# A change to a kernel

A Trainium2 kernel in raw Bass. Each change is traced through the code before it is run; then its result is given, and at the end why.

## The inputs

From the reference program:

~~~python
D_MODEL = 1024
BATCH = 1
SEQ = 256
DEPTH = 2
N_A_LAYERS = DEPTH // 2
N_B_LAYERS = DEPTH - N_A_LAYERS
LRU_WIDTH = D_MODEL
LRU_HEADS = 8
LRU_BLOCK = LRU_WIDTH // LRU_HEADS
CONV_WIDTH = 4
LRU_C = 8.0
ATTN_HEADS = 16
ATTN_HEAD_DIM = 64
ATTN_WIDTH = ATTN_HEADS * ATTN_HEAD_DIM
Q_BLOCK = 128
PEER_HEADS = 8
PEER_NKEYS = 128
PEER_EXPERTS = PEER_NKEYS * PEER_NKEYS
PEER_TOPK = 16
PEER_QDIM = 256
PEER_HALF = PEER_QDIM // 2
PEER_CHUNK = 128
PLE_DIM = 256
EPS = 1e-6
DEPTH_2 = 1
D_ATTN = D_MODEL // 2
HEAD_DIM_A = 64
N_HEADS_A = D_ATTN // HEAD_DIM_A
DILATED_PAIRS = ((128, 1), (512, 4), (2048, 16))
D_REC = D_MODEL - D_ATTN
HGRN_EXPAND = 128
N_HEADS_R = D_REC // HGRN_EXPAND
HEAD_DIM_R = D_REC // N_HEADS_R
HGRN_CHUNK = 32
D_FORGET = N_HEADS_R * HGRN_EXPAND
D_IN = 3 * D_ATTN + 2 * D_FORGET + 2 * D_REC
N_EXPERTS = 32
TOP_K = 4
D_FF = D_MODEL
SWIGLU_LIMIT = 7.0
SWIGLU_ALPHA = 1.702
MOE_BLOCK = 128
_drawn_inputs = setup_inputs
def setup_inputs(seed=0):
    out = dict(first_inputs(seed))
    for name, value in second_inputs(seed + 1).items():
        if name != "x":
            out[name + "_2"] = value
    return out
def setup_inputs(seed=0):
    import zlib
    import numpy as np
    out = dict(_drawn_inputs(seed))
    spreads = {}
    factors = {'a_b_r': 5.425,
     'a_b_i': 5.209,
     'norm_ffn': 2.799,
     'norm_ple': 4.641,
     'hgrn_lb_2': 3.028,
     'hgrn_norm_w_2': 2.674,
     'g_post_ffn_2': 3.97,
     'b_router_2': 2.669,
     'b_gu_2': 8.0,
     'b_down_2': 8.0}
    for name, (base, spread) in spreads.items():
        noise = np.random.default_rng([zlib.crc32(name.encode()), seed]).standard_normal(out[name].shape)
        drawn = base * np.exp(spread * noise) if base else spread * noise
        out[name] = __import__('jax').numpy.asarray(drawn.astype(out[name].dtype))
    for name, factor in factors.items():
        out[name] = (out[name] * factor).astype(out[name].dtype)
    return out
~~~

## The kernel

This version passes the check below. Parts that the changes do not touch are left out, as marked.

~~~python
from contextlib import ExitStack
import numpy as np
import concourse.bass as bass
from concourse import mybir
F32 = mybir.dt.float32
# ... lines 6 to 11 stand in the diff
P = 128
T = 256
TT = T // P
D = 1024
KC = D // P
# ... lines 17 to 21 left out
E2 = 32
# ... lines 23 to 28 left out
ROW = 2 * D
PAIRS = PH * TT
X_BANK, OUT_BANK = (4, 2), (6, 0)
HALF = P // 2
# ... lines 33 to 56 left out
CAP = 32
BLOCKS = E2 + T * 4 // CAP
HALVES = 12
DOWN = HALVES - KC
WIDE = BLOCKS + 2
def stream_plan():
    first, ends, engine, nth = {}, [], [], []
    count = {"A": 0, "D": 0}
# ... lines 65 to 107 left out
    one = np.ones((P, P), np.float32)
# ... lines 109 to 128 left out
def build(nc, d):
# ... lines 130 to 135 left out
    with ExitStack() as ctx:
# ... lines 137 to 142 left out
        def region(at, *shape):
            n = int(np.prod(shape))
            v = big[:, at:at + n]
            if len(shape) == 2:
                return v.rearrange("p (a b) -> p a b", a=shape[0])
            if len(shape) == 3:
                return v.rearrange("p (a b c) -> p a b c", a=shape[0], b=shape[1])
            return v
# ... lines 151 to 153 left out
        ident = small[:, 0:P]
# ... lines 155 to 180 left out
        psum = ctx.enter_context(nc.psum_tensor("psum", [P, 8, 512], F32))
        def V8(name):
            return vecs[:, V[name], :]
        hs = region(0, TT, D)
        uv_more = sb("uv_more", [P, ROW])
        uv = [region(ROW * r, ROW) for r in range(10)] + [region(22528, ROW), uv_more[:]]
        gdiag = sb("gdiag", [P, DIAGS, HALF])
        x_more = sb("x_more", [P, D])
# ... lines 189 to 195 left out
        gate_sb = region(2048, TT, D)
        ple_t = region(4096, TT, D)
        proj_w = region(24576, 2, D)
        pT = region(26624, 2, T)
        gate0 = region(27136, D)
        first = region(28672, 1, D)
# ... lines 202 to 204 left out
        v_sb = region(8192, TT, D)
# ... lines 206 to 211 left out
        row_f = region(29696, D)
        row_m, row_g = uv_more[:, 0:D], uv_more[:, D:2 * D]
        row_s, row_o = keys[:, 0:D], keys[:, D:2 * D]
# ... lines 215 to 223 left out
        crossed = [region(28672, D), region(2048, D)]
# ... lines 225 to 233 left out
        ylow = region(16384, TT, D)
# ... lines 235 to 238 left out
        sq = region(2048, TT, D)
# ... lines 240 to 248 left out
        states = region(14336, 4, 4, P)
        blast = region(31744, 4, 8)
        decay = region(31776, 4, 8)
        ysb = region(18432, TT, D)
        wring = [region(at, 2048) for at in (22528, 24576, 26624, 28672, 30720, 4096, 6144, 8192)] + [
            ring[:, r // 2, (r % 2) * 2048:(r % 2 + 1) * 2048] for r in range(4)]
        bdn = region(10240, 512)
        gT4 = region(10752, P)
        tk4 = region(10880, TT, 8)
        low = region(10896, TT)
        kept = region(10900, TT, E2)
        every = region(10964, TT, E2)
        G4 = region(11028, 4, E2)
        wr = region(11264, KC, E2)
        br = region(11520, E2)
        rank = region(11552, TT, E2)
        member = region(11616, TT, E2)
        G = region(11680, TT, E2)
        logit_bias = scratch[:, 0:E2]
# ... lines 268 to 270 left out
        nb = region(15616, BLOCKS)
        nth = region(15680, BLOCKS)
        rs = region(15744, BLOCKS)
        sel = region(15808, BLOCKS)
        rankB = region(15872, TT, WIDE)
        blocks = region(12176, 1).bitcast(I32)
        cell = region(12178, 2).bitcast(I32)
# ... lines 278 to 294 stand in the diff
        rankT = region(20480, T)
        gT = region(20736, T)
        GB = region(16096, TT, WIDE)
        loaded = [sem(f"half_loaded{i}") for i in range(2 * RING)]
        uv_loaded = [sem(f"uv_loaded{r}") for r in range(ROWS)]
        keys_loaded = sem("keys_loaded")
        x_kept, crossed_ready = sem("x_kept"), sem("crossed_ready")
# ... lines 302 to 329 left out
        moe_loaded, logits_done, gexp2_in, gexp2_out, g_ready, gT_done, gT_ready, act_ready, sig_ready = [
# ... lines 331 to 344 left out
        turn_done, actT_taken, sgt_done, sgt_taken, out_taken, moe_done = [sem(f"moe_{n}") for n in (
            "act_turned", "act_taken", "sg_turned", "sg_taken", "out_taken", "done")]
        member_ready = sem("moe_member")
        rankT_done, out_square, acc_square = sem("moe_ranks_turned"), sem("out_square"), sem("acc_square")
# ... lines 349 to 357 left out
        def _(sp):
# ... lines 359 to 419 left out
            for r in range(KC):
                sp.dma_start(wring[r], w[0, r]).then_inc(w_loaded[r], 16)
            for s in range(2):
                sp.wait_ge(tile_done, ENDS[FIRST["mix_out"] + s])
                for r in range(KC + 2 * s, KC + 2 * s + 2):
                    sp.dma_start(wring[r], w[0, r]).then_inc(w_loaded[r], 16)
            sp.wait_ge(lasts_ready, 1)
            for e in range(1, E2):
                last = sp.value_load(lasts[0:1, e:e + 1], min_val=0, max_val=BLOCKS - 2)
                for r in range(KC):
                    sp.wait_ge(up_free, last * KC + (r + 1))
                    sp.dma_start(wring[r], w[e, r]).then_inc(w_loaded[r], 16)
                for j in range(DOWN):
                    sp.wait_ge(down_free, last * DOWN + (j + 1))
                    sp.dma_start(wring[KC + j], w[e, KC + j]).then_inc(w_loaded[KC + j], 16)
            for t in range(TT):
                sp.wait_ge(y_ready, t + 1)
                sp.dma_start(d["out"][0, t * P:(t + 1) * P, :], hs[:, t, :]).then_inc(out_stored, 16)
            sp.wait_ge(out_stored, 16 * TT)
        @block.tensor
        def _(pe):
# ... lines 441 to 500 left out
            def condition_aside(s, bank):
                for k in range(KC):
# ... lines 503 to 506 left out
                    mm = pe.matmul(psum[g, bank, :], cond[:, k, :], side[1][r][:, k % 4, :], start=(k < 4), stop=(k >= 4),
                                   skip_group_check=True)
# ... lines 509 to 692 left out
            def suffix(g):
                pe.wait_ge(lm_ready, 2 if g < 2 else 4)
                for a in range(4 * g, 4 * g + 4):
# ... lines 696 to 699 left out
                    pe.matmul(z, tri, lm[g][:, a % 4, :], start=False, stop=True, skip_group_check=True).then_inc(
# ... lines 701 to 767 left out
            def chunk(c):
# ... lines 769 to 774 left out
                for a in range(REC_HEADS):
                    r = slice(CHUNK * (c % 4), CHUNK * (c % 4) + CHUNK)
# ... lines 777 to 779 left out
            def rec_out(t):
                pe.wait_ge(state_ready, 16 * t + 12)
                for a in range(REC_HEADS):
                    o = psum[:, 6 + t, a * P:(a + 1) * P]
                    pe.matmul(o, am[:, a, t, :], vr[:, t, a * P:(a + 1) * P], start=True, stop=False,
                              skip_group_check=True)
                    for j in range(4):
                        n = 4 * t + j
                        if n:
                            mm = pe.matmul(psum[CHUNK * j:CHUNK * (j + 1), 6 + t, a * P:(a + 1) * P],
                                           qe[:, a, n * CHUNK:(n + 1) * CHUNK], states[:, n % 4, a, :],
                                           start=False, stop=(j == 3), skip_group_check=True)
# ... lines 792 to 807 left out
            def dil_scores(a):
                if a >= 2:
                    pe.wait_ge(da_in, a - 1)
                r = slice(64 * (a % 2), 64 * (a % 2) + 64)
# ... lines 812 to 820 left out
            for a in range(DIL_HEADS):
# ... lines 822 to 824 left out
                for j in range(3):
                    mm = pe.transpose(psum[:, 6, j * P:(j + 1) * P], em[:, a % 2, j * P:(j + 1) * P], ident)
# ... lines 827 to 831 left out
                c = slice(a * 64, a * 64 + 64)
# ... lines 833 to 842 left out
            def turn_half(t, b):
                pe.wait_ge(hs_ready, 17 + t + t * b)
                for k in range(4):
                    c = (4 * b + k) * P
                    mm = pe.transpose(psum[:, 4 + 2 * t + b, k * P:(k + 1) * P], h[:, t, c:c + P], ident)
# ... lines 848 to 854 stand in the diff
                pe.matmul(psum[:, m % 3, 0:E2], shift_f[:, k:k + 1].to_broadcast([P, P]), wr[:, k, :],
                          start=(k == 0), stop=False)
# ... lines 857 to 860 left out
            def gather():
                for t in range(TT):
                    for c in range(4):
                        mm = pe.matmul(psum[CAP * c:CAP * (c + 1), 2, 0:256], S[:, t, :], hs[:, t, c * 256:(c + 1) * 256],
                                       start=(t == 0), stop=(t == TT - 1), skip_group_check=True)
                mm.then_inc(gather_done, 1)
            def turn_rows():
                for b in range(2):
                    mm = pe.transpose(psum[:, 2, 256 + b * P:256 + (b + 1) * P], xg[:, b * P:(b + 1) * P], ident)
                mm.then_inc(xg_turned, 1)
            for t in range(TT):
# ... lines 872 to 874 left out
                for k in range(KC):
                    mm = pe.matmul(psum[:, 3, t * E2:(t + 1) * E2], xT[:, k, t * P:(t + 1) * P], wr[:, k, :],
# ... lines 877 to 889 stand in the diff
                                   wring[k][:, g * 512:(g + 1) * 512],
                                   start=(k == 0), stop=(k == KC - 1), skip_group_check=True)
# ... lines 892 to 900 stand in the diff
                mm.then_inc(turn_done, 1)
            def turn_gates():
                for t in range(TT):
                    mm = pe.transpose(psum[:, 1, 256 + t * P:256 + (t + 1) * P], SG[:, t].rearrange("p a b -> p (a b)"),
                                      ident)
# ... lines 906 to 916 stand in the diff
            pe.wait_ge(member_ready, 1)
            strict, ones = late[:, C_MASK:C_MASK + P], late[:, C_ONES:C_ONES + P]
            for t in range(TT):
                mm = pe.matmul(psum[0:E2, 0, 0:BLOCKS], member[:, t], ones[:, 0:BLOCKS], start=(t == 0), stop=(t == 1))
# ... lines 921 to 925 left out
            pe.matmul(psum[0:E2, 0, 64:64 + BLOCKS], strict[0:E2, 0:E2], nb[0:E2, :], start=True, stop=True)
# ... lines 927 to 929 left out
            gather()
            for t in range(TT):
                mm = pe.transpose(psum[0:E2, 1, t * P:(t + 1) * P], rank[:, t, :], ident)
            mm.then_inc(rankT_done, 1)
            pe.wait_ge(g_ready, 1)
            pe.transpose(psum[:, 0, 0:P], G4.rearrange("p a b -> p (a b)"), ident)
            pe.transpose(psum[0:E2, 0, P:2 * P], G[:, 1, :], ident).then_inc(gT_done, 1)
            n = pe.value_load(blocks[0:1, 0:1], min_val=E2, max_val=BLOCKS - 1)
            pe.wait_ge(xg_taken, 1)
            turn_rows()
            pe.wait_ge(sel_ready, 1)
            pe.wait_ge(gT_ready, 1)
            for t in range(TT):
                o = psum[:, 3, 192 + t * BLOCKS:192 + (t + 1) * BLOCKS]
                pe.matmul(o, rankT[0:E2, t * P:(t + 1) * P], sel[0:E2, :], start=True, stop=False)
                pe.matmul(o, ones[0:E2, :], rs[0:E2, :], start=False, stop=True)
                pe.matmul(psum[:, 3, 192 + (2 + t) * BLOCKS:192 + (3 + t) * BLOCKS], gT[0:E2, t * P:(t + 1) * P],
                          sel[0:E2, :], start=True, stop=True)
            pe.matmul(psum[:, 3, 448:448 + BLOCKS], ident4[0:E2].rearrange("p a b -> p (a b)"), sel[0:E2, :],
                      start=True, stop=True)
            pe.matmul(psum[0:1, 3, 0:BLOCKS], late[0:E2, C_ECOL:C_ECOL + 1], sel[0:E2, :],
                      start=True, stop=True).then_inc(tables_done, 1)
# ... lines 952 to 961 left out
            with pe.Fori(0, n - 1) as i:
# ... lines 963 to 965 left out
                    pe.wait_ge(up_here, i * KC + (KC + k + 1))
                    gate_up(k)
# ... lines 968 to 975 stand in the diff
                pe.wait_ge(actT_taken, i + 1)
                turn_gates()
                for j in range(DOWN):
                    pe.wait_ge(down_here, i * DOWN + (j + 1))
                    down(j)
                pe.wait_ge(E_ready, i + 2)
                for k in range(4, KC):
                    pe.wait_ge(up_here, i * KC + (KC + k + 1))
                    gate_up(k)
                    if k == 4:
# ... lines 986 to 996 stand in the diff
            for j in range(DOWN):
                pe.wait_ge(w_loaded[KC + j], E2 * 16)
                down(j)
            for t in range(TT):
                for c in range(2):
# ... lines 1002 to 1008 stand in the diff
        def _(act):
            act.dma_start(small[:], d["small"]).then_inc(small_loaded, 16)
# ... lines 1011 to 1020 left out
            def take_row(n, row, half, bank=3):
                act.wait_ge(row_done, n + 1)
                act.activation(row[:, half * 512:(half + 1) * 512], psum[:, bank, :], ACT.Copy).then_inc(row_taken, 1)
# ... lines 1024 to 1030 left out
            for g in range(4):
                act.activation(xb[:, 2 * g:2 * g + 2, 3:3 + T], two(tile_in(m + g)), ACT.Copy).then_inc(act_took, 1)
# ... lines 1033 to 1054 left out
            def peer(l, i):
# ... lines 1056 to 1060 left out
                def batch(at, size=BATCH):
                    nth_batch = len(BATCHES) * l + BATCH_ENDS[at + size - 1]
                    cols = slice(at, at + size)
# ... lines 1064 to 1068 left out
                    for n in range(at, at + size):
                        if n >= DIAGS:
                            act.wait_ge(v_done, PICKS * l + n - DIAGS + 1)
                        act.activation(gdiag[:, n % DIAGS, :], ident2, ACT.Copy,
                                       scale=gated[:, n:n + 1]).then_inc(gdiag_ready, 1)
                def keep_x(t):
                    act.wait_ge(x_back, TT * l + t + 1)
                    act.activation(x_rows[t].rearrange("p (a b) -> p a b", a=2), psum[:, X_BANK[t]:X_BANK[t] + 2, :],
                                   ACT.Copy).then_inc(x_kept, 1)
                def cross(t, q):
                    act.wait_ge(v_done, PICKS * l + (PICKS // TT, PICKS - len(LASTS))[t])
                    r, o = slice(HALF * q, HALF * (q + 1)), slice(HALF * (1 - q), HALF * (2 - q))
                    act.activation(crossed[t][o].rearrange("p (a b) -> p a b", a=2),
                                   psum[r, X_BANK[t]:X_BANK[t] + 2, :], ACT.Copy).then_inc(crossed_ready, 1)
                m = tile0(f"peer_q{l}")
                for part, (t, blocks) in enumerate(FIRST_HEADS):
                    f, n = slice(blocks[0], blocks[-1] + 1), len(blocks)
                    act.activation(qT[:, f, t * P:(t + 1) * P],
                                   tile_in(m + 2 * part)[:, 0:n * P].rearrange("p (a b) -> p a b", a=n),
                                   ACT.Copy).then_inc(act_took, 1)
                    act.activation(scores[:, t, f, :],
                                   tile_in(m + 2 * part + 1)[:, 0:n * P].rearrange("p (a b) -> p a b", a=n),
                                   ACT.Copy).then_inc(act_took, 1)
                keep_x(0)
                exponents(0)
                for s in range(1, 4):
                    m = tile0(f"peer_q{l}") + 4 * s + 2
                    for g in range(2):
                        if s == 3:
                            batch((12, 16)[g])
                        act.activation(qT[:, 4 * s + 2 * g:4 * s + 2 * g + 2, :], two(tile_in(m + g)),
                                       ACT.Copy).then_inc(act_took, 1)
                        if s == 2 and g == 0:
                            batch(4)
                    for t in range(TT):
                        act.activation(scores[:, t, 4 * s:4 * s + 4, :],
                                       tile_in(m + 2 + t).rearrange("p (a b) -> p a b", a=4), ACT.Copy).then_inc(act_took, 1)
# ... lines 1106 to 1139 left out
            def take_aside(s, bank):
# ... lines 1141 to 1143 left out
                act.activation(mod_rows[:, s % 2, :], psum[:, bank, :], ACT.Copy).then_inc(cond_took, 1)
# ... lines 1145 to 1165 left out
            def take_features(g):
                o = (kT, qbT)[g // 2 % 2][:, 4 * (g // 4) + 2 * (g % 2):4 * (g // 4) + 2 * (g % 2) + 2, :]
                act.activation(o, two(tile_in(m + g)), ACT.Copy).then_inc(act_took, 1)
            def take_values(g):
                act.activation(v_sb[:, g % 2, g // 2 * 512:g // 2 * 512 + 512], tile_in(m + 8 + g),
                               ACT.Copy).then_inc(act_took, 1)
# ... lines 1172 to 1203 left out
            for c in range(HEADS // 2):
                act.wait_ge(o_done, c + 1)
                act.activation(oT[:, c, :], psum[:, 4 + c % 4, 0:256], ACT.Copy).then_inc(o_taken, 1)
# ... lines 1207 to 1222 left out
            for g in range(2):
                act.activation(vr[:, g, :], tile_in(m + 4 + g), ACT.Copy).then_inc(act_took, 1)
            def take_keys(a):
                act.wait_ge(kdt_done, a + 1)
                act.activation(kdt[:, a], two(psum[:, 4, 0:T]), ACT.Copy).then_inc(kdt_taken, 1)
            for g in range(2):
                take_keys(2 * g)
                act.activation(kaT[:, 2 * g:2 * g + 2, :], two(tile_in(m + 6 + g)), ACT.Copy).then_inc(act_took, 1)
                take_keys(2 * g + 1)
            for g in range(2):
                act.activation(qaT[:, 2 * g:2 * g + 2, :], two(tile_in(m + 8 + g)), ACT.Copy).then_inc(act_took, 1)
            for g in range(2):
                act.activation(va[:, g, :], tile_in(m + 10 + g), ACT.Copy).then_inc(act_took, 1)
# ... lines 1236 to 1246 left out
            for a in range(DIL_HEADS):
                act.wait_ge(da_turned, a + 1)
                act.activation(pmT[:, a % 2, :], psum[:, 6, 0:384], ACT.Copy).then_inc(da_copied, 1)
                if a + 2 < DIL_HEADS:
                    dil_exp(a + 2)
                take_row(2 + a, (row_m, row_g, row_s, row_o)[a // 2], a % 2)
# ... lines 1253 to 1255 left out
            act.activation(hs[:, 0, 0:512], tile_in(m), ACT.Square, accum_out=ss4[:, 0:1]).then_inc(out_square, 1)
            act.activation(hs[:, 1, 0:512], tile_in(m + 1), ACT.Square, accum_out=ss4[:, 1:2]).then_inc(out_square, 1)
            act.activation(hs[:, 0, 512:1024], tile_in(m + 2), ACT.Square, accum_out=ss4[:, 2:3]).then_inc(out_square, 1)
            root(16, 0)
            root(17, 0)
            act.activation(hs[:, 1, 512:1024], tile_in(m + 3), ACT.Square, accum_out=ss4[:, 3:4]).then_inc(out_square, 1)
            root(18, 1)
            def take_half(t, b):
                act.wait_ge(turned, 32 + 2 * t + b + 1)
                for k in range(4 * b, 4 * b + 4):
                    j = act.activation(xT[:, k, t * P:(t + 1) * P], psum[:, 4 + 2 * t + b, (k % 4) * P:(k % 4 + 1) * P],
                                       ACT.Copy, scale=gf[:, k:k + 1])
# ... lines 1268 to 1271 left out
            act.activation(logit_bias, psum[:, (m + 1) % 3, 0:E2], ACT.Copy).then_inc(row_taken, 1)
            root(19, 1)
            take_half(1, 0)
            act.wait_ge(gexp2_in, 1)
# ... lines 1276 to 1282 stand in the diff
            def take_rows():
                act.activation(xgT.rearrange("p a b c -> p (a b c)"), psum[:, 2, 256:512], ACT.Copy).then_inc(x_taken, 1)
            act.wait_ge(gather_done, 1)
            take_gathered()
            act.wait_ge(gT_done, 1)
            act.activation(gT[0:E2, :], psum[0:E2, 0, 0:T], ACT.Copy)
            act.activation(gT4, psum[:, 0, 0:P], ACT.Copy).then_inc(gT_ready, 1)
            act.wait_ge(xg_turned, 1)
            take_rows()
            act.wait_ge(cell_ready, 1)
            n = act.value_load(blocks[0:1, 0:1], min_val=E2, max_val=BLOCKS - 1)
            act.wait_ge(gather_done, 2)
            take_gathered()
            act.wait_ge(xg_turned, 2)
            take_rows()
            with act.Fori(0, n - 1) as i:
                act.wait_ge(gate_ready, i + 1)
                act.activation(sig, g1, ACT.Sigmoid, scale=1.702).then_inc(sig_ready, 1)
                act.wait_ge(gather_done, i + 3)
                take_gathered()
# ... lines 1303 to 1309 stand in the diff
            act.activation(sig, g1, ACT.Sigmoid, scale=1.702).then_inc(sig_ready, 1)
# ... lines 1311 to 1317 stand in the diff
                               accum_out=ss[:, t:t + 1]).then_inc(acc_square, 1)
            roots(10)
        @block.vector
        def _(dve):
            def tile_in(m, plus=0):
# ... lines 1323 to 1326 left out
            def wide(v, n):
                return v.unsqueeze(2).to_broadcast([P, v.shape[1], n])
            def square(t, src, spare=None):
                dve.tensor_tensor_reduce(out=hs[:, t, :] if spare is None else spare, in0=src, in1=src, scale=1.0,
# ... lines 1331 to 1333 left out
            def variance(t):
                dve.tensor_scalar(ms[:, t:t + 1], ss[:, t:t + 1], 1.0 / D, EPS, ALU.mult, ALU.add).then_inc(var_ready, 1)
# ... lines 1336 to 1339 left out
            def scaled(t, out=hs):
# ... lines 1341 to 1345 left out
            def gains(i, gain, gain2=None, shift=None, tiles=(0, 1), banks=None):
                for t in tiles:
                    for b in range(2):
                        dve.wait_ge(turned, 4 * i + 2 * t + b + 1)
                        x = psum[:, (4 + 2 * t if banks is None else banks) + b, :].rearrange("p (a b) -> p a b", a=4)
                        k = slice(4 * b, 4 * b + 4)
# ... lines 1352 to 1466 left out
            def peer(l, i):
# ... lines 1468 to 1484 left out
                def topk(p):
# ... lines 1486 to 1502 left out
                    dve.tensor_scalar(gexp[:, p * TOPK:(p + 1) * TOPK], cv[:], cv[:, 0:1], None,
                                      ALU.subtract).then_inc(gexp_in, 1)
# ... lines 1505 to 1664 left out
            def weighted(first_head):
                for a in range(first_head, first_head + 8):
                    dve.wait_ge(suffix_done, a + 1)
                    dve.tensor_tensor(w_sb[:, a, :], w_sb[:, a, :], psum[:, 4 + a % 4, 0:384],
                                      ALU.subtract).then_inc(aexp_in, 1)
# ... lines 1670 to 1681 left out
            dve.tensor_tensor(tiny[:, 2, 0:4], V8("lb")[:, 0:4], V8("lb")[:, 4:8], ALU.subtract).then_inc(lb_in, 1)
# ... lines 1683 to 1768 left out
            def counted(a):
                y = em[:, a % 2, :]
                dve.wait_ge(da_exp, a + 1)
                for t, c in ((0, slice(0, 128)), (1, slice(128, 384))):
# ... lines 1773 to 1781 left out
            def dil_squares(part):
                c = slice(256 * part, 256 * part + 256)
# ... lines 1784 to 1820 left out
                dve.tensor_tensor(y, y, wide(hst[:, 8 + 8 * t:16 + 8 * t], 64), ALU.mult).then_inc(hs_ready, 1)
            gains(7, V8("mix_norm"))
# ... lines 1823 to 1839 stand in the diff
                    dve.drain()
                    variance(t)
                    inverse(16 + 2 * t, t)
                    if t == 0:
                        dve.scalar_tensor_tensor(h[:, t, :], ysb[:, t, :], rstd[:, t:t + 1], h[:, t, :], ALU.mult,
                                                 ALU.add).then_inc(hs_ready, 1)
                    else:
                        for half in range(2):
                            o = slice(half * 512, (half + 1) * 512)
                            dve.scalar_tensor_tensor(h[:, t, o], ysb[:, t, o], rstd[:, t:t + 1], h[:, t, o], ALU.mult,
# ... lines 1850 to 1858 left out
                    dve.scalar_tensor_tensor(hs[:, t, :], h[:, t, :], rstd[:, t:t + 1], row_g, ALU.mult, ALU.mult)
            dve.drain()
            dve.tensor_tensor(hs[:, 0, :], hs[:, 0, :], row_s, ALU.add)
# ... lines 1862 to 1872 left out
            dve.tensor_scalar(low.unsqueeze(2), top[:, :, 0:1], -1.0, None, ALU.mult)
# ... lines 1874 to 1879 left out
            dve.tensor_tensor(hs[:, 1, :], hs[:, 1, :], row_s, ALU.add)
            counts = psum[0:E2, 0, 0:BLOCKS]
            dve.wait_ge(tables_done, 1)
            dve.tensor_scalar(nb[0:E2, :], counts, CAP + 0.5, 1.0, ALU.is_gt, ALU.add)
            dve.drain()
            for k in range(2, T // CAP):
                dve.scalar_tensor_tensor(nb[0:E2, :], counts, CAP * k + 0.5, nb[0:E2, :], ALU.is_gt, ALU.add)
# ... lines 1887 to 1894 left out
            for t in range(TT):
                dve.tensor_scalar(S[:, t, :], iota[:, 0:CAP], rank[:, t, 0:1], None, ALU.is_equal)
            dve.drain().then_inc(first_ready, 1)
            dve.wait_ge(tables_done, 3)
            dve.tensor_tensor(nth[0:E2, :], iota[0:E2, 0:BLOCKS], psum[0:E2, 0, 64:64 + BLOCKS], ALU.subtract)
# ... lines 1900 to 1903 left out
            for t in range(TT):
                dve.tensor_tensor_reduce(out=G[:, t, :], in0=every[:, t, :], in1=member[:, t, :], scale=1.0, scalar=0.0,
# ... lines 1906 to 1908 left out
            dve.drain()
            for t in range(TT):
                dve.tensor_scalar(G[:, t, :], G[:, t, :], tk[:, 50 + t:51 + t], None, ALU.mult)
            dve.drain()
            for t in range(TT):
                dve.tensor_copy(G4[:, 2 * t:2 * t + 2, :], G[:, t, :].unsqueeze(1).to_broadcast([P, 2, E2]))
            dve.drain().then_inc(g_ready, 1)
            dve.tensor_tensor(rs[0:E2, :], nth[0:E2, :], nb[0:E2, :], ALU.is_lt)
            dve.drain()
            dve.scalar_tensor_tensor(sel[0:E2, :], nth[0:E2, :], -0.5, rs[0:E2, :], ALU.is_gt, ALU.mult)
            dve.drain()
            dve.scalar_tensor_tensor(rs[0:E2, :], sel[0:E2, :], -float(CAP), nth[0:E2, :], ALU.mult, ALU.mult)
# ... lines 1921 to 1924 left out
            o = psum[:, 3, 192:192 + 4 * BLOCKS].rearrange("p (a b) -> p a b", a=4)
            dve.tensor_copy(rankB[:, :, 0:BLOCKS], o[:, 0:2])
            dve.tensor_copy(GB[:, :, 0:BLOCKS], o[:, 2:4])
            dve.tensor_copy(experts_of[0:1, 0:BLOCKS], psum[0:1, 3, 0:BLOCKS])
            dve.tensor_copy(sel4[:, 0:BLOCKS], psum[:, 3, 448:448 + BLOCKS])
# ... lines 1930 to 1933 left out
            n = dve.value_load(blocks[0:1, 0:1], min_val=E2, max_val=BLOCKS - 1)
            dve.wait_ge(gather_done, 1)
            for t in range(TT):
                j = dve.tensor_scalar(S[:, t, :], iota[:, 0:CAP], rankB[:, t, 1:2], None, ALU.is_equal)
            j.then_inc(S_ready, 1)
            with dve.Fori(0, n) as i:
                dve.wait_ge(sgt_taken, i + 1)
                for t in range(TT):
                    j = dve.tensor_scalar(SG[:, t], iota[:, 0:CAP].unsqueeze(1).to_broadcast([P, 4, CAP]),
# ... lines 1943 to 1946 left out
                for t in range(TT):
                    j = dve.tensor_scalar(S[:, t, :], iota[:, 0:CAP], rflat[:, bass.ds(i + (t * WIDE + 2), 1)], None,
# ... lines 1949 to 1951 left out
                dve.tensor_scalar(g1, psum[:, 0, 0:256], 7.0, None, ALU.min).then_inc(gate_ready, 1)
                dve.tensor_scalar(lin, psum[:, 0, 256:512], 7.0, -7.0, ALU.min, ALU.max).then_inc(up_taken, 1)
                dve.drain()
                dve.scalar_tensor_tensor(lin, lin, 1.0, g1, ALU.add, ALU.mult)
                dve.drain()
                dve.wait_ge(sig_ready, i + 1)
                dve.tensor_tensor(act_sb, lin, sig, ALU.mult).then_inc(act_ready, 1)
                dve.tensor_copy(E, sel4[:, bass.ds(i + 1, 1)].to_broadcast([P, CAP])).then_inc(E_ready, 1)
                dve.wait_ge(turn_done, i + 1)
                dve.tensor_copy(actT.rearrange("p a b -> p (a b)"), psum[:, 1, 0:256]).then_inc(actT_taken, 1)
                dve.wait_ge(cell_taken, i + 1)
                dve.tensor_copy(cell[0:1, :], experts_of[0:1, bass.ds(i + 1, 2)]).then_inc(cell_ready, 1)
            flat = [psum[:, 4 + 2 * t:6 + 2 * t, :].rearrange("p a b -> p (a b)") for t in range(TT)]
            for t in range(TT):
                dve.wait_ge(acc_square, t + 1)
                variance(t)
                dve.tensor_tensor(ysb[:, t, :], flat[t], row_o, ALU.mult)
                inverse(20 + t, t)
                dve.scalar_tensor_tensor(hs[:, t, :], ysb[:, t, :], rstd[:, t:t + 1], h[:, t, :], ALU.mult,
                                         ALU.add).then_inc(y_ready, 1)
        @block.gpsimd
        def _(pool):
            for l in range(2):
                table = d[f"peer_uv{l}"]
                pool.wait_ge(x_back, TT * l + 1)
                for n in range(PICKS):
# ... lines 1978 to 1986 left out
                        pool.wait_ge(v_done, PICKS * l + before + 1)
                    pool.indirect_dma_start(uv[r], None, table,
# ... lines 1989 to 1996 stand in the diff
            pool.dma_start(br[0:1, :], d["br"]).then_inc(moe_loaded, 16)
            for r in range(KC):
                pool.wait_ge(w_loaded[r], 16)
                pool.sem_inc(up_here, 1)
            pool.wait_ge(cell_ready, 1)
            n = pool.value_load(blocks[0:1, 0:1], min_val=E2, max_val=BLOCKS - 1)
            with pool.Fori(0, n - 1) as i:
                pool.wait_ge(cell_ready, i + 1)
                pool.sem_inc(cell_seen, 1)
# ... lines 2006 to 2008 left out
                for r in range(4):
                    pool.wait_ge(w_loaded[r], after * 16 + 16)
                    pool.sem_inc(up_here, 1)
                for r in range(KC, HALVES):
                    pool.wait_ge(w_loaded[r], e * 16 + 16)
                    pool.sem_inc(down_here, 1)
                for r in range(4, KC):
                    pool.wait_ge(w_loaded[r], after * 16 + 16)
                    pool.sem_inc(up_here, 1)
            pool.sem_inc(cell_taken, 2)
# ... lines 2019 to 2024 left out
def kernel(**inputs):
# ... lines 2026 to 2030 left out
    pairs = [a["norm_mix"], a["kv_norm"][None], a["norm_ffn"], a["norm_ple"], a["final_norm"][None], a["a_conv_w"][0],
             a["a_conv_b"], a["a_b_r"], a["a_b_i"], a["a_lambda"], a["g_pre_mix_2"], a["g_post_mix_2"],
             a["g_pre_ffn_2"], a["g_post_ffn_2"], np.concatenate([a["attn_norm_w_2"], a["hgrn_norm_w_2"]], 1),
             a["c_2"], a["hgrn_lb_2"].reshape(1, D), a["b_ada_2"].reshape(6, D)]
# ... lines 2035 to 2045 left out
    out["ple_proj"] = np.ascontiguousarray(
        a["ple_w_proj"].reshape(2, 2, P, D).transpose(0, 2, 1, 3)).reshape(2, P, 2 * D)
# ... lines 2048 to 2055 left out
    moe[:, 0:8] = a["w_gu_2"][0].reshape(E2, D, 2, 4, 256).transpose(0, 1, 3, 2, 4).reshape(E2, KC, P, 2048)
    moe[:, 8:12] = a["w_down_2"][0].reshape(E2, 4, 2, P, D).transpose(0, 1, 3, 2, 4).reshape(E2, 4, P, 2048)
    out["moe"] = moe
    out["bgu"] = np.ascontiguousarray(a["b_gu_2"][0].reshape(E2, 2, 4, 256).transpose(0, 2, 1, 3)).reshape(E2, 2048)
    out["bdn"] = a["b_down_2"][0]
# ... lines 2061 to 2064 left out
    d["out"] = nc.dram_tensor("out_0", (1, T, D), F32, kind="ExternalOutput").ap()
# ... lines 2066 to 2068 left out
~~~

## The check

Each version is built for the chip and then run in the instruction-level simulator with its race detector on. The run must end, and the outputs must be finite and agree with the reference within bounds. A version can fail by a data race, a semaphore race, a deadlock, NaN or inf, wrong values, a read of memory that it has not written, or a refusal by the build. The simulator fills memory that was never written with NaN and refuses most reads of bytes that still belong to an earlier tile.

## Change 1, to the kernel above

~~~diff
--- before.py
+++ after.py
@@ -6,6 +6,7 @@
 F32R = mybir.dt.float32r
 U32 = mybir.dt.uint32
 I32 = mybir.dt.int32
+BF16 = mybir.dt.bfloat16
 ALU = mybir.AluOpType
 ACT = mybir.ActivationFunctionType
 AX = mybir.AxisListType
@@ -278,17 +279,18 @@
         experts_of = region(16008, 72).bitcast(I32)
         lasts = region(12248, E2).bitcast(I32)
         S = region(14144, TT, CAP)
-        E = region(14272, CAP)
-        bgu = region(14336, 512)
+        E = region(14272, CAP // 2).bitcast(BF16)
+        bgu = region(2048, 2048)
+        bgu_parts = region(17152, 1024).bitcast(BF16)
         ident4 = region(14848, 4, E2)
         sel4 = region(14976, WIDE)
         xg = region(15104, 256)
-        Y = region(16384, 512)
+        Y = region(16384, 256)
         SGT = region(16896, T)
-        SG = region(17152, TT, 4, CAP)
-        xgT = region(17408, 2, 4, CAP)
-        actT = region(17920, 2, P)
-        g1 = region(18432, 256)
+        SG = region(16640, TT, 4, CAP)
+        xgT = region(18176, 2, 4, CAP)
+        actT = region(18432, 2, P)
+        g1 = region(18688, 256)
         sig = region(18944, 256)
         lin = region(19456, 256)
         act_sb = region(19968, 256)
@@ -848,7 +850,7 @@
                 mm.then_inc(turned, 1)
             turn_half(0, 0)
             turn_half(0, 1)
-            pe.wait_ge(moe_loaded, 160)
+            pe.wait_ge(moe_loaded, 144)
             m = tile0("mix_out") + 1
             pe.wait_ge(dve_took, TILE_NTH[m])
             for k in range(KC):
@@ -877,13 +879,13 @@
                                    start=(k == 0), stop=(k == KC - 1))
             mm.then_inc(logits_done, 1)
             def scatter(start=False, stop=False):
-                for t in range(TT):
-                    for c in range(2):
-                        r = slice(HALF * c, HALF * (c + 1))
-                        mm = pe.matmul(psum[:, 4 + 2 * t + c, :], SGT[r, t * P:(t + 1) * P], Y[r, :],
+                for s in range(2):
+                    for t, g in ((0, s), (0, 2 + s), (1, 1 - s), (1, 3 - s)):
+                        r, c = slice(CAP * g, CAP * (g + 1)), g % 2 * 256
+                        mm = pe.matmul(psum[:, 4 + 2 * t + g // 2, c:c + 256], SGT[r, t * P:(t + 1) * P], Y[r, :],
                                        start=start, stop=stop, skip_group_check=True)
-                    if stop:
-                        mm.then_inc(moe_done, 1)
+                        if stop and s and g // 2:
+                            mm.then_inc(moe_done, 1)
             def gate_up(k):
                 for g in range(4):
                     mm = pe.matmul(psum[CAP * g:CAP * (g + 1), 0, :], xgT[:, k % 2, k // 2, :],
@@ -892,9 +894,8 @@
                 mm.then_inc(up_free, 1)
             def bias():
                 for g in range(4):
-                    r = slice(E2 * g, E2 * (g + 1))
-                    pe.matmul(psum[CAP * g:CAP * (g + 1), 0, :], E[r, :], bgu[r, :], start=False, stop=False,
-                              skip_group_check=True)
+                    pe.matmul(psum[CAP * g:CAP * (g + 1), 0, :], E[0:3 * E2, :],
+                              bgu_parts[0:3 * E2, g * 512:(g + 1) * 512], start=False, stop=False, skip_group_check=True)
             def turn_act():
                 for j in range(2):
                     mm = pe.transpose(psum[:, 1, j * P:(j + 1) * P], act_sb[:, j * P:(j + 1) * P], ident)
@@ -906,11 +907,10 @@
                 mm.then_inc(sgt_done, 1)
             def down(j):
                 for f in range(2):
-                    for c in range(2):
-                        r = HALF * c + CAP * f
-                        mm = pe.matmul(psum[r:r + CAP, 3, :], actT[:, f, CAP * j:CAP * (j + 1)],
-                                       wring[KC + j][:, (2 * f + c) * 512:(2 * f + c + 1) * 512],
-                                       start=(j == 0), stop=(j == DOWN - 1), skip_group_check=True)
+                    for g in range(4):
+                        mm = pe.matmul(psum[CAP * g:CAP * (g + 1), 3, 0:256], actT[:, f, CAP * j:CAP * (j + 1)],
+                                       wring[KC + j][:, f * D + g * 256:f * D + (g + 1) * 256],
+                                       start=(j + f == 0), stop=(j + f == DOWN), skip_group_check=True)
                 mm.then_inc(down_free, 1)
             pe.wait_ge(E_ready, 1)
             scatter(start=True)
@@ -968,8 +968,6 @@
                 pe.wait_ge(act_ready, i + 1)
                 pe.wait_ge(sgt_taken, i + 1)
                 turn_act()
-                pe.wait_ge(out_taken, i + 1)
-                scatter()
                 pe.wait_ge(S_ready, i + 2)
                 gather()
                 pe.wait_ge(SG_ready, i + 1)
@@ -986,11 +984,12 @@
                         bias()
                 pe.wait_ge(xg_taken, i + 3)
                 turn_rows()
+                pe.wait_ge(out_taken, i + 1)
+                pe.wait_ge(sgt_taken, i + 2)
+                scatter()
             pe.wait_ge(act_ready, n)
             pe.wait_ge(sgt_taken, n)
             turn_act()
-            pe.wait_ge(out_taken, n)
-            scatter()
             pe.wait_ge(SG_ready, n)
             pe.wait_ge(actT_taken, n)
             turn_gates()
@@ -1002,7 +1001,7 @@
                     r = slice(E2 * (2 * t + c), E2 * (2 * t + c + 1))
                     pe.matmul(psum[:, 4 + 2 * t + c, :], gT4[r, :], bdn[r, :], start=False, stop=False,
                               skip_group_check=True)
-            pe.wait_ge(out_taken, n + 1)
+            pe.wait_ge(out_taken, n)
             pe.wait_ge(sgt_taken, n + 1)
             scatter(stop=True)
         @block.scalar
@@ -1276,7 +1275,6 @@
             for t in range(TT):
                 j = act.activation(every[:, t, :], logit[:, t, :], ACT.Exp, bias=low[:, t:t + 1])
             j.then_inc(gexp2_out, 1)
-            act.sem_inc(out_taken, 1)
             act.sem_inc(sgt_taken, 1)
             def take_gathered():
                 act.activation(xg, psum[:, 2, 0:256], ACT.Copy).then_inc(xg_taken, 1)
@@ -1303,7 +1301,7 @@
                 act.wait_ge(sgt_done, i + 1)
                 act.activation(SGT, psum[:, 1, 256:512], ACT.Copy).then_inc(sgt_taken, 1)
                 act.wait_ge(down_free, i * DOWN + DOWN)
-                act.activation(Y, psum[:, 3, :], ACT.Copy).then_inc(out_taken, 1)
+                act.activation(Y, psum[:, 3, 0:256], ACT.Copy).then_inc(out_taken, 1)
                 act.wait_ge(xg_turned, i + 3)
                 take_rows()
             act.wait_ge(gate_ready, n)
@@ -1311,7 +1309,7 @@
             act.wait_ge(sgt_done, n)
             act.activation(SGT, psum[:, 1, 256:512], ACT.Copy).then_inc(sgt_taken, 1)
             act.wait_ge(down_free, n * DOWN)
-            act.activation(Y, psum[:, 3, :], ACT.Copy).then_inc(out_taken, 1)
+            act.activation(Y, psum[:, 3, 0:256], ACT.Copy).then_inc(out_taken, 1)
             for t in range(TT):
                 act.wait_ge(moe_done, t + 1)
                 act.activation(hs[:, t, :], psum[:, 4 + 2 * t:6 + 2 * t, :].rearrange("p a b -> p (a b)"), ACT.Square,
@@ -1823,17 +1821,34 @@
             for r in (G4, Y, SGT, region(16008, 72), E, tk4, rankB, GB, sel4):
                 dve.memset(r, 3.0e38 if r is tk4 else 0.0)
             dve.drain()
-            for g in range(4):
+            for g in range(3):
                 dve.memset(E[E2 * g:E2 * g + 1, :], 1.0)
             dve.tensor_copy(ident4[0:E2], ident[0:E2, 0:E2].unsqueeze(1).to_broadcast([E2, 4, E2]))
             dve.drain().then_inc(E_ready, 1)
             m = tile0("mix_out")
+            def bias_part(rows):
+                dve.tensor_copy(bgu_parts[rows, :], bgu[rows, :])
+                dve.drain()
+            def bias_rest(rows):
+                dve.tensor_tensor(bgu[rows, :], bgu[rows, :], bgu_parts[rows, :], ALU.subtract)
+                dve.drain()
+            second, third = slice(E2, 2 * E2), slice(2 * E2, 3 * E2)
+            dve.wait_ge(moe_loaded, 144)
+            bias_part(slice(0, 3 * E2))
             for g in range(4):
                 t, c = g % 2, slice((g // 2) * 512, (g // 2 + 1) * 512)
                 x = tile_in(m + g)
                 dve.wait_ge(row_taken, 4)
                 dve.wait_ge(out_square, g + 1)
                 dve.tensor_tensor(ysb[:, t, c], x, row_m[:, c], ALU.mult).then_inc(dve_took, 1)
+                if g == 0:
+                    bias_rest(second)
+                    bias_part(second)
+                    bias_rest(third)
+                if g == 1:
+                    bias_part(third)
+                    bias_rest(third)
+                    bias_part(third)
                 if g >= 2:
                     dve.drain()
                     dve.tensor_tensor(ss[:, t:t + 1], ss4[:, t:t + 1], ss4[:, 2 + t:3 + t], ALU.add)
@@ -1989,8 +2004,8 @@
                                             bass.IndirectOffsetOnAxis(rows_of[:, n:n + 1], 0)).then_inc(
                                                 uv_loaded[r], 16)
             pool.wait_ge(hs_ready, 16)
-            for g in range(4):
-                pool.dma_start(bgu[E2 * g:E2 * (g + 1), :], d["bgu"][:, g * 512:(g + 1) * 512]).then_inc(moe_loaded, 16)
+            for g in range(3):
+                pool.dma_start(bgu[E2 * g:E2 * (g + 1), :], d["bgu"]).then_inc(moe_loaded, 16)
             for g in range(4):
                 pool.dma_start(bdn[E2 * g:E2 * (g + 1), :], d["bdn"][:, g % 2 * 512:(g % 2 + 1) * 512]).then_inc(moe_loaded, 16)
             pool.dma_start(wr, d["wr"]).then_inc(moe_loaded, 16)
~~~

### Trace

1. The diff in order.
 - `BF16` is added.
 - `E` becomes bf16 [P,32]. `bgu` moves to 2048..4096, and `bgu_parts` (bf16 [P,2048]) is added at 17152..18176. `Y` shrinks to 256 columns; `SG`, `xgT`, `actT` and `g1` move.
 - PE wait on `moe_loaded`: 160 to 144.
 - `scatter`: 32-row slices, 256 columns, banks 4..7, new `moe_done` condition.
 - `bias`: K=96 from `E` and `bgu_parts` into bank 0.
 - `down`: four column groups, bank 3 columns 0:256, both `f` summed there.
 - PE loop and tail: `scatter` goes to the end of the trip; `out_taken` values change.
 - ACT: the initial `out_taken` increment goes; `Y` copies 256 columns.
 - DVE: three-way split of the bias around the mix_out loop.
 - Pool: three `bgu` loads instead of four.

2. Regions. Do the new ones collide?
 - In order: Y 16384..16640, SG 16640..16896, SGT 16896..17152, parts 17152..18176, xgT 18176..18432, actT 18432..18688, g1 18688..18944, sig 18944..19200, lin 19456..19712. They are disjoint.
 - actT and g1 lie in `ysb` (18432..20480), as the old g1, sig, lin and act_sb did. `ysb` is last read for the `h` update, before the loop's writes on the same DVE. Its final write follows `acc_square`, hence `moe_done`, after all reads of actT.
 - `E` takes 16 words, 14272..14288.

3. `bgu` at 2048..4096. `sq`, `gate_sb` and `crossed[1]` share it. The `wring` slots are 4096..10240 and 22528 up, so no slot touches it.
 - The DMA waits `hs_ready` 16, and the printed 17th increment is the `h` write inside the mix_out loop, so 16 ends the attention outputs. The uses of `sq` are left out.
 - `bgu_parts` lies in `ylow`. The passing version already cleared 16384..17152 there at this point; `gains(7, ...)` has by then waited for all turned halves. The later readers of `ylow` are not printed, and no printed line reads it afterwards.

4. `moe_loaded`. Three bgu, four bdn, one wr and one br load give 9 × 16 = 144. PE and DVE both wait for the full total, so no partial count can satisfy either.
 - Can the new DVE wait hang? Pool needs only `hs_ready` 16, already incremented by DVE before the memsets. The printed loads contain no other wait. Closed.

5. Bias split. `d["bgu"]` is [32,2048], matching each 32-row destination.
 - `bias_part(0:96)` stores the high part in all rows.
 - At g=0, rows 32..63 become x−hi, rounded to the middle part; rows 64..95 of `bgu` become x−hi while their parts still hold hi.
 - At g=1 the third parts become mid, `bgu` loses mid, and the parts become lo. Every step is followed by `dve.drain()` in `bias_part` or `bias_rest`.
 - Start partitions 32 and 64 agree between the two SBUF inputs, so the VectorE quadrant hazard does not arise.
 - hi + mid + lo recovers about 24 bits.

6. `bias()` matmul. `E[0:96,32]` and `bgu_parts[0:96,512]` are both bf16, start at partition 0, and write fp32 to `psum[32g:32g+32, 0, :]`; a full-height 32-column tile is what `gate_up` uses.
 - `E` starts with ones in rows 0, 32, 64, which are the three parts of expert 0. Later `sel4`, built from `ident4` with four copies, gives rows e, 32+e, 64+e. Rows 96..127 are not read. 0 and 1 are exact in bf16.
 - Is `bgu_parts` ready? `E_ready` 1 is incremented before the split, so it does not guard it. PE also passes `member_ready` and `sel_ready` before the expert pass; `gT_ready` depends on `g_ready`, which DVE increments well after the split and its drains. That orders the first read.

7. `down`. `w_down` is stored as [p, f, D], so `f * D + g * 256` is output columns 256g..256g+255 for row 256j+128f+p. `actT[:, f, 32j:...]` is the same row set.
 - `start` holds only at j=0, f=0, once per quadrant g. `stop` at j+f=4 holds only at j=3, f=1. With one start per quadrant no start clears another's bits. All 128 rows × 256 columns are written before `Y` is read.

8. `scatter` data. `SG` holds four copies, so rows 32g..32g+31 of `SGT` are the slots again, and `Y` rows there hold columns 256g. Destination bank 4+2t+g//2, column (g%2)·256 is correct.
 - With `start=True`, does the second start in bank 4 clear the first half's bits? Yes: the Trainium skill's PSUM page says it clears the whole bank on those quadrants. Both halves hold zeros, since `Y` and `SGT` were memset, so the next write either overwrites or adds to zero with equal result.

9. Row tiles. The PSUM page warns that different row tiles must not write one bank at once, and bank 4 now takes g=0 and g=1.
 - Order: g0→4, g2→5, g1→6, g3→7, g1→4, g3→5, g0→6, g2→7. The second g1 must follow g1→6 on its own rows. The TensorE page says matmuls start and complete in program order, so g0→4 has completed by then. g3→5 follows g3→7, hence g2→5 is over. g0→6 starts after g1→4 started, hence after g1→6. g2→7 starts after g3→5 started, hence after g3→7.
 - After the bdn matmuls (rows 0, 1, 2, 3 to banks 4, 5, 6, 7): g0→4 reuses the row; g2→5 waits for row 2's bank 6, so bank 5 is done; g1→6 follows it; g3→7 reuses the row. Closed by rotation.

10. Loop waits. `out_taken` now starts at 0, `sgt_taken` at 1.
 - Trip 0: four downs give `down_free` 4; ACT copies SGT (`sgt_taken` 2) and Y (`out_taken` 1). PE's end waits for 1 and 2. ACT reaches both before its wait on `xg_turned` 3, and PE issued `turn_rows` already. No cycle.
 - Trip 10: waits 11 and 12, matching. Last trip i=n−2: n−1 and n. Tail: Y gives n and SGT n+1, matching the final waits.
 - Was the removed wait protecting bank 3? The next trip's `down` now follows the end-of-trip `out_taken`, so ACT's read is over. The next `Y` copy waits `down_free` and the next `SGT` copy waits `sgt_done`; both follow the scatter in PE's completion order. Bank 1 keeps its `sgt_taken` and `actT_taken` waits.

11. `moe_done`. Increments come at s=1 for (0,3) and (1,2). At the first, both tile 0 banks have all their writes; ACT then reads banks 4 and 5 while PE writes 6 and 7. At the second, tile 1 is complete.

12. Weighing. No fault follows from the printed lines. The riskiest accesses are the scatters from different row tiles into one bank, closed by the rotated order and in-order matmuls, and the `bgu` load into reused space, closed as far as printed by `hs_ready` 16. Residual doubts are the width-changing bitcast and unseen readers of the reused regions. The forecast is that the check passes.

Verdict before the run: it passes the check (chance of passing: 82 in 100).

### Result

The version failed with a data race.

~~~text
PsumBankConflict: PSUM bank conflict (core 0): PE WRITE(psum) and the earlier PE WRITE(psum) both use PSUM bank 4, partitions 0-31, and nothing orders them: the earlier instruction is PE instruction #3682 and engine PE is only synchronized with PE instructions through #3665. PSUM collision: two Tensor Engine matmuls from different row tiles (stationary operands at SBUF partitions 0 and 32, tiling mode 32x128) write the same PSUM bank quadrant (partitions 0-127 and 0-127) without ordering. The PE array runs different row tiles of one tiling mode concurrently; on trn2 this is NRT error 1004 (PSUM_COLLISION) at 4 or more fp32 columns per matmul and silently wrong sums at 1-2 columns.
Prior Instruction I-6420 :  PE Matmult wait:S[moe_bias_onehot]>=1 out=[dt.float32@psum_set+2048:[[4096, 128], [1, 256]]] in=[dt.float32@big_set+16384:[[32768, 32], [1, 256]], dt.float32@big_set+16896:[[32768, 32], [1, 128]]] start_tensor_calc=True stop_tensor_calc=False tile_size=(32, 128) tile_position=(0, 0) 
Current Instruction I-6424 :  PE Matmult out=[dt.float32@psum_set+2304:[[4096, 128], [1, 256]]] in=[dt.float32@big_set+1064960:[[32768, 32], [1, 256]], dt.float32@big_set+1065472:[[32768, 32], [1, 128]]] start_tensor_calc=True stop_tensor_calc=False tile_size=(32, 128) tile_position=(32, 0) 
~~~

## Trying a fix

The message names the first `scatter(start=True)`: after `E_ready` 1, PE #3682 multiplies rows 0..31 into bank 4, columns 0:256. I-6424 then multiplies rows 32..63 into bank 4, columns 256:512. PE is synchronized only through #3665, so nothing orders the two row tiles. The change's `for s in range(2)` set this off: 32-row tiles give every bank two row tiles, where the old 64-row tiles gave it one. Step 9 took queue order and rotation as a guard; neither is a completion wait. The tail repeats the slip: the `bdn` matmuls write banks 5 and 6 from rows 32 and 64, then `scatter(stop=True)` writes them from rows 64 and 32. This repair puts a completion wait at both places; the build has no semaphore left, so `moe_done` carries the counts.

~~~diff
--- before.py
+++ after.py
@@ -879,6 +879,9 @@
                                    start=(k == 0), stop=(k == KC - 1))
             mm.then_inc(logits_done, 1)
-            def scatter(start=False, stop=False):
+            def scatter(count, start=False, stop=False):
                 for s in range(2):
+                    if s:
+                        mm.then_inc(moe_done, 1)
+                        pe.wait_ge(moe_done, count)
                     for t, g in ((0, s), (0, 2 + s), (1, 1 - s), (1, 3 - s)):
                         r, c = slice(CAP * g, CAP * (g + 1)), g % 2 * 256
@@ -914,5 +917,5 @@
                 mm.then_inc(down_free, 1)
             pe.wait_ge(E_ready, 1)
-            scatter(start=True)
+            scatter(1, start=True)
             pe.wait_ge(member_ready, 1)
             strict, ones = late[:, C_MASK:C_MASK + P], late[:, C_ONES:C_ONES + P]
@@ -987,5 +990,5 @@
                 pe.wait_ge(out_taken, i + 1)
                 pe.wait_ge(sgt_taken, i + 2)
-                scatter()
+                scatter(i + 2)
             pe.wait_ge(act_ready, n)
             pe.wait_ge(sgt_taken, n)
@@ -1000,9 +1003,11 @@
                 for c in range(2):
                     r = slice(E2 * (2 * t + c), E2 * (2 * t + c + 1))
-                    pe.matmul(psum[:, 4 + 2 * t + c, :], gT4[r, :], bdn[r, :], start=False, stop=False,
-                              skip_group_check=True)
+                    mm = pe.matmul(psum[:, 4 + 2 * t + c, :], gT4[r, :], bdn[r, :], start=False, stop=False,
+                                   skip_group_check=True)
+            mm.then_inc(moe_done, 1)
+            pe.wait_ge(moe_done, n + 1)
             pe.wait_ge(out_taken, n)
             pe.wait_ge(sgt_taken, n + 1)
-            scatter(stop=True)
+            scatter(n + 2, stop=True)
         @block.scalar
         def _(act):
@@ -1312,5 +1317,5 @@
             act.activation(Y, psum[:, 3, 0:256], ACT.Copy).then_inc(out_taken, 1)
             for t in range(TT):
-                act.wait_ge(moe_done, t + 1)
+                act.wait_ge(moe_done, n + (t + 3))
                 act.activation(hs[:, t, :], psum[:, 4 + 2 * t:6 + 2 * t, :].rearrange("p a b -> p (a b)"), ACT.Square,
                                accum_out=ss[:, t:t + 1]).then_inc(acc_square, 1)
~~~

Each half of `scatter` holds four distinct banks, and the wait separates the halves. Successive scatters are separated by `turn_act` and the wait on `actT_taken`. `moe_done` reaches 1 at the start, n after n-1 trips, n+1 after `bdn` and n+2 in the last scatter. The two final increments make n+3 and n+4, which ACT now awaits. A waiter on `moe_done` in a left-out line would break this; a later fault in the moved regions is the larger risk. Chance of passing: 82 in 100.

The patched version passed the check.

The run confirms that the check accepts the patched version, which was not run on a chip. The patch cures the fault: a completion wait now parts the two halves of `scatter`, and another follows the `bdn` matmuls. It gives up any overlap of the two halves, and of `bdn` with the last `scatter`. The `bdn` wait is argued from the same rule; no run tested it alone. A wait is not the only possible repair inside `scatter`: the old layout, with one row tile to a bank, needed none there. That the build has no semaphore left cannot be checked against the printed lines. No further place to mend shows in the printed lines.

## Why change 1 failed

The Trainium skill's PSUM page decides it: different row tiles must not write one bank at once, and software must order them. Before the change `scatter` gave each bank one 64-row tile, so no such order was needed inside it.

That page says a real collision raises an error or leaves wrong sums. Whether this pair overlaps on a chip is unclear: three matmuls stand between. The failing version was not run there.

The trace in hindsight. The forecast was wrong, and step 9 is where it went wrong. It found the right place, bank 4 taking `g=0` and `g=1`, cited the row-tile warning, and then closed it with "Closed by rotation".

It assumed that a matmul on a row tile starts only after the previous one on that row tile has completed. The TensorE page gives starts and completions in program order, but it also says that one matmul's drain overlaps the next one's fill, so a later start does not prove an earlier completion. The PSUM page puts the ordering on software, and no wait or explicit drain stood inside `scatter`. Step 9's own list of row tiles and banks already shows two row tiles in every bank.

The `bdn` part of step 9 rests on the same argument, so it falls with it. Step 12 repeats that closure when it says that no fault follows from the printed lines, and it is false for the same reason. The patched version waits there too, but the failing run stopped before the tail, so no run showed that conflict.

To carry over. When a change alters the row tiles or the PSUM banks of matmuls, list row tile against PSUM bank for every matmul; if two row tiles of one tiling mode meet in a bank and quadrant, look for explicit synchronization rather than relying on issue order or disjoint columns.
